# A change to a kernel

A Trainium2 kernel in raw Bass. Each change is traced through the code before it is run; then its result is given, and at the end why.

## The inputs

From the reference program:

~~~python
D_MODEL = 1024
BATCH = 1
SEQ = 256
DEPTH = 1
N_MEM = 256
D_FF = 2816
NORM_EPS = 1e-6
NEG_INF = -1e30
FORCE_SCORE = 1e4
NSA_HEADS = 8
NSA_GROUPS = 2
NSA_HPG = NSA_HEADS // NSA_GROUPS
NSA_HEAD_DIM = 64
CMP_BLOCK = 32
CMP_STRIDE = 16
CMP_HIDDEN = 256
SEL_BLOCK = 64
SEL_TOPK = 16
WINDOW = 512
WIN_QBLOCK = 128
SEL_QCHUNK = 16
REL_BUCKETS = 32
REL_MAX_DIST = 128
DN_HEADS = 4
DN_HEAD_DIM = 128
DN_CONV = 4
DN_CHUNK = 64
X_HEADS = 4
X_HEAD_DIM = 128
N_BRANCH = 3
NSA_Q = NSA_HEADS * NSA_HEAD_DIM
NSA_KV = NSA_GROUPS * NSA_HEAD_DIM
DN_W = DN_HEADS * DN_HEAD_DIM
X_W = X_HEADS * X_HEAD_DIM
IN_SPLITS = (NSA_Q, 6 * NSA_KV, 3 * NSA_HEADS, 3 * DN_W, DN_HEADS, DN_HEADS, DN_W, X_W)
IN_WIDTH = NSA_Q + 6 * NSA_KV + 3 * NSA_HEADS + 3 * DN_W + 2 * DN_HEADS + DN_W + X_W
DEPTH_2 = 2
D_CONV = D_MODEL // 2
D_POOL = D_MODEL // 2
CONV_K = 31
POOL_WINDOWS = (2, 4, 8, 16)
N_POOL_GROUPS = len(POOL_WINDOWS)
POOL_GROUP = D_POOL // N_POOL_GROUPS
N_BRANCHES = 2
def setup_inputs(seed=0):
    out = dict(first_inputs(seed))
    for name, value in second_inputs(seed + 1).items():
        if name != "x":
            out[name + "_2"] = value
    return out
def setup_inputs(seed=0):
    import zlib
    import numpy as np
    out = dict(_drawn_inputs(seed))
    spreads = {}
    factors = {'ffn1_pre_norm': 2.872,
     'ffn1_post_norm': 4.124,
     'cmp_pos_k': 8.0,
     'dn_out_norm': 3.703,
     'mem_norm': 8.0,
     'mix_post_norm': 4.019,
     'ffn2_pre_norm': 4.852,
     'ffn2_post_norm': 6.469,
     'mixer_norm_g_2': 5.493,
     'b_ada_2': 3.068,
     'conv_b_2': 8.0,
     'conv_ln_g_2': 8.0,
     'conv_ln_b_2': 8.0,
     'b_conv_out_2': 8.0,
     'pool_scale_2': 3.626,
     'ffn_norm_g_2': 3.329,
     'b_router_group_2': 8.0,
     'b_router_expert_2': 8.0}
    for name, (base, spread) in spreads.items():
        noise = np.random.default_rng([zlib.crc32(name.encode()), seed]).standard_normal(out[name].shape)
        drawn = base * np.exp(spread * noise) if base else spread * noise
        out[name] = jnp.asarray(drawn.astype(out[name].dtype))
    for name, factor in factors.items():
        out[name] = (out[name] * factor).astype(out[name].dtype)
    return out
~~~

## The kernel

This version passes the check below. Parts that the changes do not touch are left out, as marked.

~~~python
from contextlib import ExitStack
import numpy as np
import concourse.bass as bass
from concourse import mybir
from concourse.alu_op_type import AluOpType as ALU
F32 = mybir.dt.float32
F32R = mybir.dt.float32r
BF16 = mybir.dt.bfloat16
ACT = mybir.ActivationFunctionType
X_AXIS = mybir.AxisListType.X
P = 128
T = 256
# ... lines 13 to 21 left out
ADA_RING = 4
# ... lines 23 to 25 left out
CMP_BLOCK, CMP_STRIDE, CMP_HIDDEN = 32, 16, 256
NCMP = T // CMP_STRIDE - 1
# ... lines 28 to 71 left out
        for what, k in GU_D:
# ... lines 73 to 239 left out
SHARED = {
# ... lines 241 to 260 left out
    **shared("cmp_products", [(n, 1) for n in ("parts_mm", "cmp_mm", "cmp_scores", "pct_mm", "cmp_values")]),
# ... lines 262 to 287 left out
NORM_BANK = {k: 3 if k in (0, 5, 7, 10) else 0 for k in NARROW}
# ... lines 289 to 294 left out
def mixer_events(event):
# ... lines 296 to 338 left out
    event("scores", 0)
    fill(16)
    event("turn_parts", 0)
# ... lines 342 to 352 left out
    event("scores", 1)
# ... lines 354 to 358 left out
    event("cmp_values", 0)
    for g in range(1, 4):
        fill(40)
        if g < 3:
            event("scores", g + 1)
# ... lines 364 to 367 left out
            fill(8)
        event("values", g)
    event("out_low", 0)
    fill(TILE_UNITS * 24)
SPLIT_AT = {("q", 0): (), ("q", 1): (), ("w1", 3): (4,), ("q", 2): (5,), ("q", 3): (6,), ("memq", 0): (7,), ("memq", 1): (),
            ("w1", 7): (8,), ("memq", 2): (9,), ("memq", 3): (10,), ("gate", 0): (11, 12)}
def splits_at(n):
    stage, m, split = STREAM[n]
# ... lines 376 to 382 stand in the diff
        if what == "token":
            TOKEN_BANK[n] = 1 - (last[0] if open_bank[0] is None else open_bank[0])
            last[0] = TOKEN_BANK[n]
        elif what == "out_low":
            transposing[0] = False
        elif what == "stream":
            stage, m, _ = STREAM[n]
# ... lines 390 to 395 stand in the diff
                    FILL_BANK[n] = 1 - last[0]
                last[0] = FILL_BANK[n]
            held = not part[2] or (stage, m) == ("v", 0) or stage == "w1" and m % 4 < 3
# ... lines 399 to 404 stand in the diff
        def s(name):
            name = SHARED.get(name, (name, 0))[0]
            if name not in sems:
                sems[name] = ctx.enter_context(nc.semaphore(name))
            return sems[name]
        def after(name, count):
            return SHARED.get(name, (name, 0))[1] + count
        def sb(name, shape, dt=F32, where=ctx):
            return where.enter_context(nc.sbuf_tensor(name, shape, dt))
# ... lines 414 to 438 left out
        over_pair = sb("over_pair", [P, TILE])
        acts = ExitStack()
        ahi = sb("ahi", [P, 2, T], F32R, acts)
        alo = sb("alo", [P, 2, T], F32R, acts)
        acts.close()
        over_acts = sb("over_acts", [P, TILE])
        mod = sb("mod", [P, LAYERS * 48])
        c_act = sb("c_act", [P, D])
        gscale = sb("gscale", [P, LAYERS * 2 * DC])
        acc = ctx.enter_context(nc.psum_tensor("acc", [P, DC * T], F32))
        work = [ctx.enter_context(nc.psum_tensor(f"work{i}", [P, 512], F32)) for i in range(4)]
        acc_c = acc[:, :].rearrange("p (c t) -> p c t", t=T)
        def first_out(k):
            bank = (1, 2, 3, 0, 2, 1, 3, 1)[k]
            return acc[:, bank * 512:bank * 512 + T] if 3 <= k < 7 else work[bank][:, 0:T]
        def const(name):
            a, b = CONST[name]
            return lasting[:, a:b] if a < NLIVE else passing[:, a - NLIVE:b - NLIVE]
        def par(name):
            return params[:, PARAM[name][0]:PARAM[name][1]]
        def col(name, m):
            return params[:, PARAM[name][0] + m:PARAM[name][0] + m + 1]
        def spread(ap, shape, steps):
            return bass.AP(tensor=ap.tensor, offset=ap.offset, ap=[list(ap.ap[0])] + [[st, n] for st, n in zip(steps, shape)])
# ... lines 463 to 504 left out
        pt = flat_hf
        pcT = pt[:, 0:GROUPS * T].rearrange("p (g t) -> p g t", t=T)
# ... lines 507 to 555 left out
        EVAC = {}
        for r, (stage, what, _) in enumerate(STREAM):
            if stage.rstrip("01") in ("memk", "dn", "z", "dv", "q", "kv", "memq", "gate", "a", "p", "G") or (
                    (stage, what) in (("memv", 2), ("memv", 3), ("v", 1))):
                EVAC[r] = len(EVAC)
        def evacuated(eng, stage, m):
            eng.wait_ge(s("tile_evac"), EVAC[START[stage] + m] + 1)
# ... lines 563 to 577 left out
        def _(sp):
# ... lines 579 to 582 left out
            def load(r, i=None):
# ... lines 584 to 596 left out
                        sp.wait_ge(s("pe_tile"), START["a0"] if q is None else q + 1)
# ... lines 598 to 600 left out
                        sp.wait_ge(s("pe_tile"), START[f"conv{l}"] + 4)
                    else:
                        sp.wait_ge(s("pe_tile"), SPLITS[last_split(l, (slot - SIDE) % AHEAD)] + 1)
# ... lines 604 to 606 left out
                    sp.wait_ge(s("pe_tile"), along(q + 1, i, RING))
                turn = RING if l is not None else RAW
                src = wstream[r] if i is None else wstream[bass.ds(r + turn * i, 1)].rearrange("o p c -> (o p) c")
                sp.dma_start(tiles[slot][:], src).then_inc(s(landed(slot)), 16)
            def load_ada(a, i=None):
                if a >= ADA_RING:
                    sp.wait_ge(s("ada_done"), along(a - ADA_RING + 1, i, ADA_RING))
                src = ada_d[a] if i is None else ada_d[bass.ds(a + ADA_RING * i, 1)].rearrange("o p c -> (o p) c")
                sp.dma_start(ada_tiles[:, a % ADA_RING, :], src).then_inc(s(f"ada_loaded{a % ADA_RING}"), 16)
# ... lines 616 to 623 left out
            while r < len(STREAM):
                stage = STREAM[r][0]
                if stage in TILES_OF and r == START[stage] + RAW:
                    turns = (TILES_OF[stage] - RAW) // 6
                    first = ADA_AT.get(stage)
                    if first is not None:
                        if stage == "ffn2":
                            sp.wait_ge(s("pe_tile"), START["wout"])
# ... lines 632 to 655 left out
                else:
                    load(r)
                    for early in EARLY.get(r, ()):
# ... lines 659 to 665 left out
        def _(pool):
            pool.wait_ge(s("pe_tile"), 2)
            pool.dma_start(mem_in[:, :], mem_d.rearrange("p c t -> p (c t)")).then_inc(s("mem_loaded"), 16)
            pool.wait_ge(s("pe_tile"), 10)
# ... lines 670 to 679 left out
            for l in range(LAYERS):
                pool.wait_ge(s("flag_ready"), after("flag_ready", l + 1))
                with pool.If(pool.value_load(overflow[0:1, l:l + 1], min_val=0, max_val=1) > 0):
                    pool.wait_ge(s("pe_tile"), START[f"moe{l}"] + 6 * EXPERTS)
                    def unit(u, gu, d, i):
                        if u > 0:
                            pool.wait_ge(s(f"spare_free{l}"), along(u, i, 4))
                        half = slice(512 * (u % 2), 512 * (u % 2) + 512)
                        def tile(r):
                            at = START[f"moe{l}"] + r
                            src = wstream[at:at + 1, :, half] if i is None else wstream[bass.ds(at + 24 * i, 1), :, half]
                            return src.rearrange("o p c -> (o p) c")
# ... lines 692 to 699 left out
        def _(pe):
            reader = {}
            def claim(banks, name, count):
                for b in banks:
                    if b in reader:
                        pe.wait_ge(s(reader[b][0]), after(*reader[b]))
                    reader[b] = (name, count)
# ... lines 707 to 709 left out
            def wide_part(k, bank, j, n=DC, src=hf):
                if j == 0:
                    claim([bank], "norm_var", VARS[k])
                per = n // NORM_PARTS[k]
                pe.wait_ge(s("norm_sq"), NORM_AT[k] + j + 1)
                for m in range(j * per, (j + 1) * per):
                    mm = pe.matmul(work[bank][:, 0:T], ones, src[:, m, :], start=(m == 0), stop=(m == n - 1))
                if m == n - 1:
                    mm.then_inc(s("norm_sum"), 1)
            def wide_sum(k, bank, n=DC):
                for j in range(NORM_PARTS[k]):
                    wide_part(k, bank, j, n)
            def norm_part(k, j, added=None):
                bank = NORM_BANK[k]
                if j == 0:
                    claim([bank], *row_reader[k])
# ... lines 726 to 729 left out
                for m in (2 * j, 2 * j + 1):
                    for q in range(QT):
                        mm = pe.matmul(work[bank][:, q:q + 1], hf[:, m, q * P:(q + 1) * P], ones[:, 0:1],
# ... lines 733 to 735 left out
            def hold(bank, n):
                if bank in reader:
                    pe.wait_ge(s(reader[bank][0]), after(*reader[bank]))
                for _ in range(n):
                    pe.matmul(work[bank][:, :], zero[:, :], spread(zero[:, 0:1], (512,), (0,)), start=True, stop=True)
# ... lines 741 to 766 left out
            def halved_tiles(r, banks, part):
                for n in range(4):
                    h, l = tile_ready(r + n % 2)
                    for c in range(4 * (n // 2), 4 * (n // 2) + 4):
                        pe.wait_ge(s("h_ready"), DC * H_INDEX[part] + c + 1)
                        a = slice(c * P, (c + 1) * P)
# ... lines 773 to 775 left out
                        mm.then_inc(s("pe_tile"), 1)
            def first_tiles(r, banks, part):
                tiles = [tile_ready(r + n) for n in range(len(banks))]
                for c in range(DC):
                    pe.wait_ge(s("h_ready"), DC * H_INDEX[part] + c + 1)
                    a = slice(c * P, (c + 1) * P)
                    for bank, (h, l) in zip(banks, tiles):
                        mm = product(work[bank][:, 0:T], [((h[:, a], l[:, a]), (hhi[:, c, :], hlo[:, c, :]))],
                                     start=(c == 0), stop=(c == DC - 1))
                        if c == DC - 1:
                            mm.then_inc(s("pe_tile"), 1)
            def feature_tile(r, xh, xl, bank):
                h, l = tile_ready(r)
                claim([bank], "tile_evac", EVAC[r] + 1)
                if l is None:
                    for c in range(DC):
                        mm = pe.matmul(work[bank][:, 0:T], h[:, c * P:(c + 1) * P], hf[:, c, :],
                                       start=(c == 0), stop=(c == DC - 1))
                    mm.then_inc(s("pe_tile"), 1)
                    return
                for c in range(DC):
                    a = slice(c * P, (c + 1) * P)
                    mm = product(work[bank][:, 0:T], [((h[:, a], l[:, a]), (xh[:, c, :], xl[:, c, :]))],
                                 start=(c == 0), stop=(c == DC - 1))
                mm.then_inc(s("pe_tile"), 1)
            def memory_values(r, m):
                h, l = tile_ready(r)
                if m == 0:
                    for q in range(QT):
                        claim([2 + q], "tile_evac", EVAC[START["memv"] + 2 + q] + 1)
                for q in range(QT):
                    t = slice(q * P, (q + 1) * P)
# ... lines 808 to 810 left out
                mm.then_inc(s("pe_tile"), 1)
            def stream_part(r, a, b, last):
                stage, m, _ = STREAM[r]
                if a == 0:
                    tile_ready(r)
                    if stage == "w1" and m == 0:
                        pe.wait_ge(s("flat_ready"), 1)
                    if stage == "w1" and m % 4 == 0:
                        claim([FILL_BANK[r]], "hidden_part", m // 4 + 1)
# ... lines 820 to 825 stand in the diff
                if stage == "w1":
                    w = tiles[SLOT[r]]
                    for jj in range(a, b):
                        v, j = m // 4, 4 * (m % 4) + jj
                        mm = pe.matmul(bank[32 * jj:32 * jj + 30, 0:T], flat[:, v, j, :], w[:, jj * T:(jj + 1) * T],
                                       start=False, stop=False, skip_group_check=True)
                else:
                    h, l = whi[NUMBER[r] % AHEAD], wlo[NUMBER[r] % AHEAD]
                    for k in range(a, b):
                        if stage == "v":
                            q, c = k // 12, k % 12 // 3
                            t = slice(q * P, (q + 1) * P)
                            w = slice(c * T, (c + 1) * T)
                            x = ((hhi, hhi, hlo)[k % 3])[:, 4 * m + c, t]
                            mm = pe.matmul(bank[:, q * T:(q + 1) * T], x, ((h, l, h)[k % 3])[:, w],
# ... lines 841 to 847 stand in the diff
            def wide_tile(r, xh, xl, out, kc=4):
                h, l = tile_ready(r)
                for m in range(2):
                    mm = product(out[:, m * T:(m + 1) * T],
                                 [((h[:, c * T + m * P:c * T + (m + 1) * P], l[:, c * T + m * P:c * T + (m + 1) * P]),
                                   (xh[:, c, :], xl[:, c, :])) for c in range(kc)])
                mm.then_inc(s("pe_tile"), 1)
            def router_part(l, j):
# ... lines 856 to 865 left out
            def out_tiles(stage, ready, count, k, hold_last, hold_after, layer=None):
                for n in range(DC):
# ... lines 868 to 872 left out
                    for j in range(2):
                        for c in range(4):
                            if m2 == 0 and j == 0 and c % 2 == 0:
                                pe.wait_ge(s(ready), count + 2 * half + c // 2 + 1)
                            a = slice(c * T + j * P, c * T + (j + 1) * P)
# ... lines 878 to 880 left out
                    mm.then_inc(s("pe_tile"), 1)
# ... lines 882 to 894 left out
            def swiglu(stage, out_reader, out_count):
# ... lines 896 to 899 left out
                def step(r, what, f, i):
# ... lines 901 to 914 left out
                    if what == "d":
                        pe.wait_ge(s("act_ready"), along(base + f + 1, i, 4))
                        for m in range(DC):
                            c = slice(m * P, (m + 1) * P)
# ... lines 919 to 922 left out
                    else:
                        bank = work[2 * p + (what == "u")]
                        for c in range(DC):
                            mm = product(bank[:, 0:T], [((h[:, c * P:(c + 1) * P], l[:, c * P:(c + 1) * P]),
                                                         (hhi[:, c, :], hlo[:, c, :]))], start=(c == 0), stop=(c == DC - 1))
                    mm.then_inc(s("pe_tile"), 1)
# ... lines 929 to 967 left out
            def scores(g):
                if g == 0:
                    pe.wait_ge(s("tile_evac"), EVAC[START["gate"] - 1] + 1)
# ... lines 971 to 975 left out
                elif g == 1:
                    claim(["acc"], "sm_bias", 2)
                    for br in range(2):
                        for h in both_groups:
                            d = slice(DH * (h // HPG), DH * (h // HPG) + DH)
                            a = (br * HEADS + h) * P
                            mm = pe.matmul(acc[:, a:a + P], qT[d, h % HPG, 0:P], kvT[d, 2 + br, 0:P],
                                           start=True, stop=True)
                else:
                    claim(["acc"], "sm_bias", g + 1)
                    for h in both_groups:
                        d = slice(DH * (h // HPG), DH * (h // HPG) + DH)
                        mm = pe.matmul(acc_c[:, h, :], qT[d, h % HPG, P:T], kvT[d, g, :], start=True, stop=True)
                mm.then_inc(s("sm_scores"), 1)
            def transposes(g, r):
                if r % 2 == 0:
                    pe.wait_ge(s("sm_probs"), 2 * g + r // 2 + 1)
                claim([0], "pt_ready", 4 * g + r + 1)
                for b in range(4):
                    mm = pe.transpose(work[0][:, b * P:(b + 1) * P],
                                      soft[g % 2][:, (4 * r + b) * P:(4 * r + b + 1) * P], ident)
                mm.then_inc(s("pt_mm"), 1)
            def values(g):
                pe.wait_ge(s("pt_ready"), 4 * g + 4)
                if g == 0:
                    claim([2, 3], "olo_ready", 4)
                    for h in range(4):
                        for q in range(QT):
                            for k in range(QT):
                                b = ((4 * q + h) * 2 + k) * P
                                mm = pe.matmul(work[2 + h // 2][:, (h % 2) * T + q * P:(h % 2) * T + (q + 1) * P],
                                               vmem[:, k, h * P:(h + 1) * P], pt[:, b:b + P],
# ... lines 1008 to 1010 left out
                for n in range(16):
# ... lines 1012 to 1016 left out
                    mm = pe.matmul(out, vtok[:, k, br * P + DH * gr:br * P + DH * gr + DH], pt[:, u * P:(u + 1) * P],
# ... lines 1018 to 1020 left out
            def units(chunk):
                return [(4 * chunk + h, h, slice(chunk * P, (chunk + 1) * P)) for h in range(4)]
            def event(what, n, part=None):
# ... lines 1024 to 1071 left out
                elif what == "z":
# ... lines 1073 to 1076 left out
                    for u in range(8):
                        a = slice(u * P, (u + 1) * P)
                        mm = pe.matmul(acc[:, a], dn_b[:, a], dn_invT[:, a], start=True, stop=True)
                    mm.then_inc(s("dn_z_mm"), 1)
                elif what == "x":
# ... lines 1082 to 1084 left out
                    for u in range(8):
                        a = slice(u * P, (u + 1) * P)
# ... lines 1087 to 1089 left out
                    for u in range(8):
                        a = slice(u * P, (u + 1) * P)
                        mm = pe.matmul(acc[:, (8 + u) * P:(9 + u) * P], dn_z[:, a], dn_inv[:, a], start=True, stop=True)
                    mm.then_inc(s("dn_x_mm"), 1)
                elif what == "token":
                    if n == 2:
                        pe.wait_ge(s("dn_silu"), after("dn_silu", 3))
                    claim([TOKEN_BANK[n]], ("dn_ktok", "dn_vtok")[n // 2], n % 2 + 1)
                    for u, h, t in units(n % 2):
                        mm = pe.transpose(work[TOKEN_BANK[n]][:, h * P:(h + 1) * P], dnc[:, (4, 8)[n // 2] + h, t], ident)
                    mm.then_inc(s("dn_tok_mm"), 1)
                elif what == "vw":
# ... lines 1102 to 1105 left out
                    for h in range(4):
                        a, b = slice(h * P, (h + 1) * P), slice((4 + h) * P, (5 + h) * P)
# ... lines 1108 to 1110 left out
                elif what == "state":
                    pe.wait_ge(s("dn_vw"), after("dn_vw", 2))
                    claim([2], "dn_state", 1)
                    for h in range(4):
                        a = slice(h * P, (h + 1) * P)
                        mm = pe.matmul(work[2][:, a], dn_kd[:, a], dn_vn[:, a], start=True, stop=True)
                    mm.then_inc(s("dn_state_mm"), 1)
                elif what == "v1":
                    pe.wait_ge(s("dn_state"), after("dn_state", 1))
                    claim([3], "dn_v1", 1)
                    for h in range(4):
                        a, b = slice(h * P, (h + 1) * P), slice((4 + h) * P, (5 + h) * P)
# ... lines 1123 to 1125 left out
                elif what == "out":
                    pe.wait_ge(s("dn_v1"), after("dn_v1", 1))
                    claim(["acc"], "dn_scaled", 1)
                    for h in range(4):
                        a, b = slice(h * P, (h + 1) * P), slice((4 + h) * P, (5 + h) * P)
# ... lines 1131 to 1150 left out
                elif what == "scores":
                    scores(n)
                elif what == "turn_parts":
# ... lines 1154 to 1176 left out
                elif what == "cmp_scores":
                    pe.wait_ge(s("cmp_kv"), after("cmp_kv", 5))
                    claim(["acc"], "cmp_bias", 5)
                    for q in range(QT):
                        for h in both_groups:
                            d = slice(DH * (h // HPG), DH * (h // HPG) + DH)
# ... lines 1183 to 1200 left out
                elif what == "cmp_values":
# ... lines 1202 to 1207 left out
                    mm.then_inc(s("cmp_values"), 1)
# ... lines 1209 to 1222 left out
            for l in range(LAYERS):
# ... lines 1224 to 1228 left out
                for m in range(3):
                    claim([m], "tile_evac", EVAC[START[f"a{l}"] + m] + 1)
# ... lines 1231 to 1254 left out
                for m in range(DC):
                    a = slice(m * P, (m + 1) * P)
                    mm = product(acc_c[:, m, :], [((h[:, a], lo[:, a]), (phi[:, m // 2, :], plo[:, m // 2, :]))])
                mm.then_inc(s("pe_tile"), 1)
# ... lines 1259 to 1299 left out
                def event(what, p, k):
# ... lines 1301 to 1357 left out
                                mm.then_inc(s("pe_tile"), 1)
# ... lines 1359 to 1369 left out
                    elif what == "d":
# ... lines 1371 to 1376 left out
                        for e in range(4):
                            if e % 2 == 0:
                                w, _ = tile_ready(r + e // 2)
                            own = slice(SLOTS * e, SLOTS * e + SLOTS)
# ... lines 1381 to 1383 left out
                                mm.then_inc(s("pe_tile"), 1)
# ... lines 1385 to 1400 left out
                with pe.If(pe.value_load(overflow[0:1, l:l + 1], min_val=0, max_val=1) > 0):
# ... lines 1402 to 1406 left out
                    with pe.Fori(0, EXPERTS) as u:
# ... lines 1408 to 1412 left out
                        for bank in (2, 3):
                            for f in range(2):
                                for c in range(DC):
                                    w = gate2[:, 2 * c + bank - 2, f * P:(f + 1) * P]
                                    mm = pe.matmul(work[bank][:, f * T:(f + 1) * T], w, hf[:, c, :],
# ... lines 1418 to 1428 left out
        def _(act):
            done = [0, 0]
            def hi(n, i=None, turn=6):
                if n >= len(SPLITS):
                    return
                tile_loaded(act, SPLITS[n], i, turn)
                if n in SPLIT_AFTER:
                    act.wait_ge(s("pe_tile"), SPLIT_AFTER[n] + 1)
                elif n >= AHEAD:
                    act.wait_ge(s("pe_tile"), along(SPLITS[n - AHEAD] + 1, i, turn))
# ... lines 1439 to 1445 stand in the diff
                act.activation(out, src, func).then_inc(s("tile_evac"), 1)
                done[0] += 1
            def square(j, src):
                a = slice(j * 512, (j + 1) * 512)
                act.activation(flat_hf[:, a], src[:, a], ACT.Square).then_inc(s("norm_sq"), 1)
            def squares_x(update):
                for j in range(4):
                    act.wait_ge(s("x_ready"), 4 * (update - 1) + j + 1)
                    square(j, xflat)
# ... lines 1455 to 1459 left out
                        act.wait_ge(s("pe_tile"), end)
# ... lines 1461 to 1472 left out
            def high_h(part, chunks=range(DC)):
                for c in chunks:
                    act.wait_ge(s("hf_done"), DC * HF_INDEX[part] + c + 1)
                    act.activation(hhi[:, c, :], hf[:, c, :], ACT.Copy).then_inc(s("h_high"), 1)
# ... lines 1477 to 1483 left out
            def memory(at):
# ... lines 1485 to 1493 left out
                if at in MEM_HIGH:
                    j = MEM_HIGH.index(at)
                    act.wait_ge(s("mem_scaled"), after("mem_scaled", j + 1))
                    act.activation(memhi[:, 2 * j:2 * j + 2, :], hf[:, 2 * j:2 * j + 2, :], ACT.Copy
# ... lines 1498 to 1504 left out
                        act.wait_ge(s("pe_tile"), along(r + 1, i, 12))
# ... lines 1506 to 1542 left out
            for q in range(QT):
                act.wait_ge(s("pe_tile"), START["memv"] + 4)
                act.activation(vmem[:, q, :], work[2 + q][:, :], ACT.Copy).then_inc(s("tile_evac"), 1)
                done[0] += 1
            act.wait_ge(s("small_mm"), after("small_mm", 1))
            act.activation(small[:, :, 0:32], work[0][:, 0:64].rearrange("p (q f) -> p q f", q=QT), ACT.Copy
# ... lines 1549 to 1586 left out
            def exps(g):
# ... lines 1588 to 1591 left out
                for u in range(n):
                    src = acc if g == 0 else soft[g % 2]
                    a = act.activation(soft[g % 2][:, u * w:(u + 1) * w], src[:, u * w:(u + 1) * w], ACT.Exp,
# ... lines 1595 to 1597 left out
            def o_high(b, n):
                act.wait_ge(s("o_mm"), n)
                for j in range(2):
                    a = act.activation(ohi[:, b, 2 * j:2 * j + 2, :].rearrange("p c t -> p (c t)"),
                                       work[2 + j][:, :], ACT.Copy)
                    a.then_inc(s("o_high"), 1)
            def event(what, n, part=None):
                if what == "stream":
# ... lines 1606 to 1608 left out
                    if stage == "gate":
                        if m == 3:
                            act.wait_ge(s("dn_out"), after("dn_out", 1))
                        evac(n, gates[:, m, :], FILL_BANK[n])
                    if stage == "w1" and m % 4 == 3:
                        act.wait_ge(s("pe_tile"), n + 1)
                        act.activation(parts[m // 4][:, :], work[FILL_BANK[n]][:, 0:T], ACT.Copy
# ... lines 1616 to 1618 left out
                    if stage == "v" and m == 1:
                        act.wait_ge(s("pe_tile"), n + 1)
                        act.activation(vtok[:, :, :], work[FILL_BANK[n]][:, :].rearrange("p (q f) -> p q f", q=QT),
                                       ACT.Copy).then_inc(s("tile_evac"), 1)
                        done[0] += 1
                    elif stage in ("q", "kv", "memq"):
                        evac(n, {"q": qT, "kv": kvT, "memq": qmem}[stage][:, m, :], FILL_BANK[n])
# ... lines 1626 to 1639 left out
                elif what == "z":
                    act.wait_ge(s("dn_z_mm"), after("dn_z_mm", n))
                    act.activation(dn_z[:, :], acc[:, 0:8 * P], ACT.Copy).then_inc(s("dn_z"), 1)
                elif what == "token" and n >= 2:
                    act.wait_ge(s("dn_tok_mm"), n + 1)
                    for u in range(4 * (n - 2), 4 * (n - 2) + 4):
                        a = act.activation(dn_vb[:, u * P:(u + 1) * P], work[TOKEN_BANK[n]][:, (u % 4) * P:(u % 4 + 1) * P],
                                           ACT.Copy, scale=sm[:, 184 + u:185 + u])
                    a.then_inc(s("dn_vtok"), 1)
                elif what == "vw":
                    act.wait_ge(s("dn_vw_mm"), after("dn_vw_mm", 1))
                    act.activation(dn_vn[:, 0:4 * P], acc[:, 0:4 * P], ACT.Copy).then_inc(s("dn_vw"), 1)
                    act.activation(dn_w, acc[:, 4 * P:8 * P], ACT.Copy, scale=-1.0).then_inc(s("dn_vw"), 1)
                elif what == "state":
                    act.wait_ge(s("dn_state_mm"), after("dn_state_mm", 1))
                    act.activation(dn_s, work[2][:, :], ACT.Copy).then_inc(s("dn_state"), 1)
                elif what == "v1":
                    act.wait_ge(s("dn_v1_mm"), after("dn_v1_mm", 1))
                    act.activation(dn_vn[:, 4 * P:8 * P], work[3][:, :], ACT.Copy).then_inc(s("dn_v1"), 1)
                elif what == "out":
                    act.wait_ge(s("dn_o_mm"), after("dn_o_mm", 1))
                    act.activation(flat_hf[:, 0:4 * T], acc[:, 0:4 * T], ACT.Square).then_inc(s("dn_osq"), 1)
                elif what == "osum":
                    act.wait_ge(s("dn_ovar"), after("dn_ovar", 1))
                    act.activation(sm[:, 240:248], sm[:, 240:248], ACT.Sqrt).then_inc(s("dn_oroot"), 1)
                elif what == "hidden":
                    act.wait_ge(s("parts_mm"), after("parts_mm", 1))
                    for v in range(2):
                        a = T + 64 * v
# ... lines 1669 to 1675 stand in the diff
                    exps(n)
                elif what == "cmp_mm":
                    act.wait_ge(s("cmp_mm"), after("cmp_mm", 1))
                    act.wait_ge(s("att_pads"), 1)
                    act.activation(kcmp[:, 0:NCMP], work[0][:, 0:NCMP], ACT.Copy).then_inc(s("cmp_kv"), 1)
                    for j in range(HPG):
                        act.activation(vcmp[32 * j:32 * j + NCMP, :, j, :],
                                       work[0][32 * j:32 * j + NCMP, 64:64 + 2 * DH].rearrange("p (g d) -> p g d", d=DH),
                                       ACT.Copy).then_inc(s("cmp_kv"), 1)
                elif what == "cmp_scores":
                    act.wait_ge(s("cmp_centred"), 1)
                    act.activation(scmp[:, :, :].rearrange("p a b -> p (a b)"),
                                   scmp[:, :, :].rearrange("p a b -> p (a b)"), ACT.Exp).then_inc(s("cmp_exp"), 1)
                elif what == "cmp_turn":
                    act.wait_ge(s("pct_mm"), after("pct_mm", 1))
                    act.activation(pt[:, 0:512], work[0][:, :], ACT.Copy).then_inc(s("pct_ready"), 1)
                elif what == "transposes":
                    g, r = n
                    if g == 1 and r == 0:
                        act.wait_ge(s("cmp_values"), after("cmp_values", 1))
                    act.wait_ge(s("pt_mm"), 4 * g + r + 1)
                    act.activation(pt[:, r * 512:(r + 1) * 512], work[0][:, :], ACT.Copy).then_inc(s("pt_ready"), 1)
                elif what == "values" and n == 0:
                    o_high(2, 1)
                elif what == "out_low":
                    o_high(0, 2)
            mixer_events(event)
            for m in range(4):
                if m == 0:
                    evacuated(act, "gate", 23)
                g = gates[:, :, :].rearrange("p (b c) t -> p b c t", b=3)[:, :, 2 * m:2 * m + 2, :].rearrange(
                    "p b c t -> p b (c t)")
                act.activation(g, g, ACT.Sigmoid).then_inc(s("gate_open"), 1)
            for n in range(12):
                hi(NUMBER[START["branch"] + n] + AHEAD)
                if n % 3 == 2:
                    act.wait_ge(s("merged"), n // 3 + 1)
                    m = 2 * (n // 3)
                    act.activation(hhi[:, m:m + 2, :], hf[:, m:m + 2, :], ACT.Copy).then_inc(s("merged_high"), 1)
# ... lines 1715 to 1717 left out
                    act.wait_ge(s("pe_tile"), START["wout"] + m + 1)
# ... lines 1719 to 1731 left out
            for l in range(LAYERS):
# ... lines 1733 to 1746 left out
                for m in range(8):
# ... lines 1748 to 1751 left out
                    evac(r, (pair_a, pair_b)[m % 2][:, (m // 2) % 2, :], m % 4, (ACT.Copy, ACT.Sigmoid)[m % 2])
                for m in range(4):
                    evac(START[f"p{l}"] + m, ppad[:, m, 16:16 + T], m % 4)
                for m in range(16):
# ... lines 1756 to 1763 left out
                    if m == SPLIT_G:
# ... lines 1765 to 1770 left out
                        act.activation(yhi[:, :, :], yconv[:, :, :], ACT.Copy).then_inc(s("y_high"), 1)
                hi(NUMBER[START[f"pool{l}"]] + AHEAD)
                for m in range(4):
                    hi(NUMBER[START[f"conv{l}"] + m] + AHEAD)
                    act.wait_ge(s("mixed"), 4 * l + m + 1)
                    act.activation(hhi[:, 2 * m:2 * m + 2, :], hf[:, 2 * m:2 * m + 2, :], ACT.Copy
# ... lines 1777 to 1786 left out
                for b in range(4):
                    act.wait_ge(s("ht_mm"), 4 * l + b + 1)
                    act.activation(hhi[:, 2 * b:2 * b + 2, :].rearrange("p c t -> p (c t)"),
                                   acc[:, b * 512:(b + 1) * 512], ACT.Copy, scale=roots_of[:, 2 + b // 2:3 + b // 2]
# ... lines 1791 to 1794 left out
                def scaled_shifted(out, src, c):
                    g, b = (2 * l + 1) * DC + c, l * 48 + 3 * DC + c
                    return act.activation(out, src, ACT.Identity, bias=mod[:, b:b + 1], scale=gscale[:, g:g + 1])
                def event(what, p, k):
# ... lines 1799 to 1804 left out
                    elif what == "V":
                        act.wait_ge(s("selectT_mm"), base + p + 1)
                        act.activation(selectT[:, p, :], work[1][:, 0:T], ACT.Copy).then_inc(s("selectT_ready"), 1)
# ... lines 1808 to 1814 left out
                        act.wait_ge(s("pe_tile"), moe_tile(l, "gu", p, 15) + 1)
# ... lines 1816 to 1818 left out
                    elif what == "T":
                        act.wait_ge(s("turn_mm"), base + p + 1)
                        act.activation(pair_a[:, 1, :], work[1][:, T:2 * T], ACT.Copy).then_inc(s("act_turned"), 1)
                    elif what == "Y":
                        act.wait_ge(s("pe_tile"), moe_tile(l, "d", p, 4 * k + 3) + 1)
# ... lines 1824 to 1830 left out
                        act.activation(yshi[:, k * 512:(k + 1) * 512], work[2 + k][:, :], ACT.Copy,
# ... lines 1832 to 1846 left out
        def _(dve):
# ... lines 1848 to 1858 left out
            def variance(k, n, times=1.0, src=None):
                dve.wait_ge(s("norm_sum"), k + 1)
                dve.tensor_scalar(var[:], src if src is not None else work[0][:, 0:T], times ** 2 / n,
# ... lines 1862 to 1879 left out
            def scaled_chunk(m, src, gain):
                return dve.scalar_tensor_tensor(hf[:, m, :], src(m), gain(m), row_of[0], ALU.mult, ALU.mult)
            def scaled_pair(j, src, gain):
                scaled_chunk(2 * j, src, gain)
                return scaled_chunk(2 * j + 1, src, gain)
            def normalise(part, src, gain, between=None):
                for c in range(DC + 1):
                    if c < DC:
                        scaled_chunk(c, src, gain).then_inc(s("hf_done"), 1)
# ... lines 1889 to 1892 left out
            def modulated(part, src, scale):
                for c in range(DC + 2):
                    if c < DC:
                        scaled_chunk(c, src, scale).then_inc(s("scaled"), 1)
                    if part in H_INDEX and c > 1:
                        rest_chunk(part, c - 2)
            def memory(at):
                if at == MEM_SUM:
                    variance(1, D, src=work[3][:, 0:T])
# ... lines 1902 to 1912 left out
                if at in MEM_LOW:
                    j = MEM_LOW.index(at)
                    c = slice(2 * j, 2 * j + 2)
# ... lines 1916 to 1923 left out
            def add_branch(n, gain):
                for j in range(5):
                    if j < 4:
                        scaled_pair(j, lambda m: acc_c[:, m, :], gain).then_inc(s("branch_part"), 1)
                    if j > 0:
                        dve.wait_ge(s("branch_part"), 4 * n + j)
                        c = slice(2 * j - 2, 2 * j)
# ... lines 1931 to 2013 left out
            dve.wait_ge(s("tile_evac"), EVAC[START["memv"] + 3] + 1)
# ... lines 2015 to 2021 left out
            for stage, count in (("dn", 8), ("z", 4), ("dv", 4)):
                for m in range(count):
# ... lines 2024 to 2028 left out
                    src = convin[:, k % 3, :]
                    own(dve.tensor_scalar(dnc[:, k, :], src[:, 3:3 + T], col("dn_conv", 4 * k + 3), None, ALU.mult))
                    for i in range(3):
                        ins = dve.scalar_tensor_tensor(dnc[:, k, :], src[:, i:i + T], col("dn_conv", 4 * k + i),
# ... lines 2033 to 2043 left out
            def flatten():
                evacuated(dve, "kv", 1)
                halves = flat.rearrange("p v j (g c) -> p v j g c", g=GROUPS)
                for v in range(2):
                    for g in range(GROUPS):
                        for jp in range(2):
                            base = kvT[DH * g:DH * g + DH, v, jp:jp + 1]
                            src = spread(base, (16, NCMP), (2, CMP_STRIDE))
                            ins = dve.tensor_copy(halves[DH * jp:DH * jp + DH, v, :, g, :], src)
# ... lines 2053 to 2058 left out
            def maxima(g):
# ... lines 2060 to 2071 left out
                if g == 1:
                    for br in range(2):
                        a = slice(br * HEADS * P, (br + 1) * HEADS * P)
# ... lines 2075 to 2115 left out
            def event(what, n, part=None):
# ... lines 2117 to 2140 left out
                elif what == "products":
# ... lines 2142 to 2147 left out
                    for u in range(8):
                        a = slice(u * P, (u + 1) * P)
# ... lines 2150 to 2159 left out
                elif what == "turn":
                    dve.wait_ge(s("dn_turned"), after("dn_turned", 1))
                    for j in range(2):
                        a = slice(j * 512, (j + 1) * 512)
# ... lines 2164 to 2178 left out
                elif what == "x":
                    dve.wait_ge(s("dn_xT_mm"), after("dn_xT_mm", n))
                    for j in range(2):
                        a = slice(j * 512, (j + 1) * 512)
# ... lines 2183 to 2188 left out
                elif what == "token" and n < 2:
                    dve.wait_ge(s("dn_tok_mm"), n + 1)
                    dve.wait_ge(s("dn_scales"), after("dn_scales", 1))
                    bank = work[TOKEN_BANK[n]]
                    for u in range(4 * n, 4 * n + 4):
                        ins = dve.tensor_scalar(dn_kb[:, u * P:(u + 1) * P], bank[:, (u % 4) * P:(u % 4 + 1) * P],
                                                sm[:, 216 + u:217 + u], None, ALU.mult)
                        if n == 0:
                            ins = dve.tensor_scalar(dn_kd[:, u * P:(u + 1) * P], bank[:, (u % 4) * P:(u % 4 + 1) * P],
# ... lines 2198 to 2222 left out
                elif what == "scores":
# ... lines 2224 to 2257 left out
                elif what == "out_low":
# ... lines 2259 to 2281 left out
                dve.wait_ge(s("pe_tile"), r + 1)
# ... lines 2283 to 2315 left out
            for l in range(LAYERS):
# ... lines 2317 to 2367 left out
                def pooling(g):
                    w = WINDOWS[g]
                    src, reach = ppad[:, g, :], 1
                    bufs = [pair_a[:, :, :].rearrange("p f t -> p (f t)")[:, 0:16 + T],
                            pair_b[:, :, :].rearrange("p f t -> p (f t)")[:, 0:16 + T]]
                    while reach < w:
# ... lines 2374 to 2376 left out
                        own(dve.tensor_tensor(dst[:, a:16 + T], src[:, a:16 + T], src[:, a - reach:16 + T - reach],
                                              ALU.add))
                        src, reach = dst, 2 * reach
                    mean = rt[:, 0:T]
                    own(dve.tensor_scalar(mean, src[:, 16:16 + T], 1.0 / w, None, ALU.mult))
                    own(dve.tensor_tensor(mean[:, 0:16], src[:, 16:32], const("inv_count")[:, 16 * g:16 * g + 16], ALU.mult))
# ... lines 2383 to 2394 left out
                variance(k + 1, 512, src=work[1][:, 0:T])
# ... lines 2396 to 2405 left out
                dve.wait_ge(s("pe_tile"), START[f"pool{l}"] + 1)
                evacuated(dve, f"G{l}", 15)
                for m in range(4):
# ... lines 2409 to 2413 left out
                    dve.wait_ge(s("pe_tile"), START[f"conv{l}"] + m + 1)
# ... lines 2415 to 2420 left out
                    c = slice(2 * m, 2 * m + 2)
# ... lines 2422 to 2428 left out
                        dve.wait_ge(s("pe_tile"), START[f"wout{l}"] + m + 1)
# ... lines 2430 to 2443 left out
                for q in range(QT):
                    a = slice(36 * q, 36 * q + 36)
# ... lines 2446 to 2507 left out
                for q in range(QT):
                    ins = chosen(slice(0, 2), q)
# ... lines 2510 to 2536 left out
                def event(what, p, k):
# ... lines 2538 to 2541 left out
                    elif what == "rest":
                        if k == 0:
                            shares()
                        for q in range(QT):
                            ins = chosen(slice(2 * (k + 1), 2 * (k + 2)), q)
                        ins.then_inc(s("slots_ready"), 1)
                    elif what == "V":
                        dve.wait_ge(s("selectT_mm"), base + p + 1)
                        dve.wait_ge(s("selectT_ready"), base + p + 1)
                        for j in range(4):
                            rows = slice(SLOTS * j, SLOTS * j + SLOTS)
# ... lines 2553 to 2558 left out
                    elif what == "Y":
# ... lines 2560 to 2562 left out
                        c = slice(k * 512, (k + 1) * 512)
# ... lines 2564 to 2666 left out
def host_stream(a):
# ... lines 2668 to 2679 left out
    for r, (stage, m, _) in enumerate(STREAM):
        l = int(stage[-1]) if stage[-1] in "01" and stage not in ("ffn1", "w1") else 0
        name = stage.rstrip("01") if stage not in ("ffn1", "w1") else stage
        if name == "moe":
# ... lines 2684 to 2688 left out
            else:
                rows = slice(k * P, (k + 1) * P)
                out[r] = np.concatenate(np.concatenate([g[:, rows], u[:, rows]], axis=2), axis=1)
        elif name in ("ffn1", "ffn2"):
# ... lines 2693 to 2756 left out
~~~

## The check

Each version is built for the chip and then run in the instruction-level simulator with its race detector on. The run must end, and the outputs must be finite and agree with the reference within bounds. A version can fail by a data race, a semaphore race, a deadlock, NaN or inf, wrong values, a read of memory that it has not written, or a refusal by the build. The simulator fills memory that was never written with NaN and refuses most reads of bytes that still belong to an earlier tile. The race detector takes semaphore waits and drains, with what follows from them, as order. Queue order serves between TensorE's matmuls and transposes, except in the row-tile case below; on another engine it does not order a compute instruction's write after an earlier compute instruction's read, whatever the distance. It also counts as data races, when nothing orders them, two engines on one PSUM bank and 32-partition quadrant, reads included; two matmuls from different row tiles of one tiling mode into one bank and quadrant; and two Pool instructions in which different Q7 cores both read or both write the same 16 partitions, the cores being counted from each operand's start partition. A wait on an engine's compute instruction covers its earlier compute instructions. Most reads of SBUF or PSUM bytes last written under another tensor's name are refused, padding included.

## Change 1, to the kernel above

~~~diff
--- before.py
+++ after.py
@@ -376,7 +376,7 @@
     if (stage, m) in SPLIT_AT:
         return [NUMBER[START["q"]] + k for k in SPLIT_AT[(stage, m)]]
     return [NUMBER[n] + AHEAD] if split else []
-FILL_BANK, TOKEN_BANK = {}, {}
+FILL_BANK, TOKEN_BANK, GATE_HALF = {}, {}, {}
 def assign_banks():
     last, open_bank, transposing = [0], [None], [True]
     def event(what, n, part=None):
@@ -390,6 +390,7 @@
             if part[0] == 0:
                 if stage == "gate" and transposing[0]:
                     FILL_BANK[n] = 1
+                    GATE_HALF[n] = len(GATE_HALF) % 2
                 elif (stage, m) == ("v", 1) or stage == "w1" and m % 4:
                     FILL_BANK[n] = FILL_BANK[n - 1]
                 else:
@@ -399,6 +400,9 @@
             open_bank[0] = FILL_BANK[n] if held else None
     mixer_events(event)
 assign_banks()
+FIRST_HALVED = min(GATE_HALF)
+def fill_columns(n):
+    return slice(T * GATE_HALF.get(n, 0), T * GATE_HALF.get(n, 0) + T)
 def program(nc, wstream, ada_d, c_d, consts_d, params_d, x_d, mem_d, rows_d, out_d):
     with ExitStack() as ctx:
         sems = {}
@@ -820,6 +824,9 @@
                         clear([work[FILL_BANK[r]][:, :]])
                     elif (stage, m) == ("v", 0):
                         claim([FILL_BANK[r]], "tile_evac", EVAC[r + 1] + 1)
+                    elif r in GATE_HALF and r > FIRST_HALVED:
+                        pe.wait_ge(s("tile_evac"), EVAC[r] - 1)
+                        reader[FILL_BANK[r]] = ("tile_evac", EVAC[r] + 1)
                     elif stage not in ("w1", "v"):
                         claim([FILL_BANK[r]], "tile_evac", EVAC[r] + 1)
                 bank = work[FILL_BANK[r]]
@@ -841,7 +848,7 @@
                                            start=(m == 0 and k == 0), stop=(m == 1 and k == 23), skip_group_check=True)
                         else:
                             c = k // 3
-                            mm = pe.matmul(bank[:, 0:T], ((h, h, l)[k % 3])[:, c * P:(c + 1) * P],
+                            mm = pe.matmul(bank[:, fill_columns(r)], ((h, h, l)[k % 3])[:, c * P:(c + 1) * P],
                                            ((hhi, hlo, hhi)[k % 3])[:, c, :], start=(k == 0), stop=(k == 23))
                 if last:
                     mm.then_inc(s("pe_tile"), 1)
@@ -1439,7 +1446,7 @@
                 act.activation(whi[n % AHEAD][:], tiles[SLOT[SPLITS[n]]][:], ACT.Copy).then_inc(s("hi_done"), 1)
             def evac(r, out, bank, func=ACT.Copy):
                 act.wait_ge(s("pe_tile"), r + 1)
-                src = work[bank][:, 0:T]
+                src = work[bank][:, fill_columns(r)]
                 if len(out.shape) == 3:
                     src = src.rearrange("p (q f) -> p q f", q=QT)
                 assert EVAC[r] == done[0]
@@ -1669,7 +1676,7 @@
                         act.activation(hidden[:, v, :, :],
                                        work[0][:, a:a + 64].rearrange("p (m f) -> p m f", m=2)[:, :, 0:30], ACT.Silu
                                        ).then_inc(s("hidden_ready"), 1)
-                elif what == "scores" and n == 0:
+                elif what == "turn_parts":
                     act.wait_ge(s("dn_out"), after("dn_out", 1))
                     exps(0)
                 elif what == "probs" and n > 0:
~~~

### Trace

1. The hunks, in order.
   - `GATE_HALF` is a new host-side dict beside `FILL_BANK`.
   - `GATE_HALF[n] = len(GATE_HALF) % 2` gives gate tiles streamed while `transposing[0]` is true an alternating half of PSUM bank work[1].
   - `FIRST_HALVED` and `fill_columns(n)` map a tile to columns 0:256 or 256:512, and to 0:256 for tiles not in the dict.
   - In `stream_part`, halved gates after the first replace `claim` with a wait of `tile_evac >= EVAC[r] - 1`, and `reader` is written by hand.
   - The stream matmul writes `bank[:, fill_columns(r)]`.
   - `evac` on ScalarE reads `work[bank][:, fill_columns(r)]`.
   - ScalarE's `exps(0)`, with its `dn_out` wait, moves from event `("scores", 0)` to `("turn_parts", 0)`.

2. Table construction. `assign_banks` runs `mixer_events(event)` at import. Its branch is `if stage == "gate" and transposing[0]: FILL_BANK[n] = 1`, followed by the new line. The right-hand side of `GATE_HALF[n] = len(GATE_HALF) % 2` is evaluated before insertion, so the first gate gets 0, the second 1, the third 0. `part[0] == 0` holds once per tile, so no tile is numbered twice. After `out_low`, `transposing[0]` is False, so any gate opened later would alternate banks, use columns 0:T and take the ordinary `claim`. `min(GATE_HALF)` is the first gate, provided one streams before `out_low`. The `fill` calls of 16, 40, 40, 40 and several 8s between scores 0 and out_low make that so unless `fill` is unusual; its body is left out.

3. Shape and legality. A work bank is `[P, 512]` F32, one 2 KiB bank. Half 1 is columns 256:512, which is 256 fp32 values and stays in the bank. The ScalarE source has width 256 as before, and `gates[:, m, :]` is two-dimensional as an output, so the rearrange is not taken. Other callers of `evac`, such as `START[f"a{l}"]` or `p{l}` tiles, are not in the dict and still read 0:T. Nothing to refuse here.

4. Accumulation bits. Tile r in half 1 opens with `start=(k == 0)`. The Trainium skill's PSUM page says that a first matmul clears written-bits over the whole 2 KiB bank on the written quadrants, but clears no data. Would this destroy tile r-1's sum in half 0? Tile r-1's last matmul has `stop=(k == 23)` and precedes tile r on the TensorE queue; nothing accumulates onto half 0 afterwards, so its data survives. The values are not harmed.

5. Reuse of the same half. Tile r overwrites the half of tile r-2. `evac` asserts `EVAC[r] == done[0]` and increments once, so the evacuation of r-2 brings `tile_evac` to EVAC[r-2]+1. Gate numbers in EVAC are consecutive, making that EVAC[r]-1. With EVAC[gate 0]=e, gate 1 waits for e, satisfied before gate 0 is evacuated; gate 2 waits for e+1, gate 0 evacuated; gate 3 waits for e+2, gate 1 evacuated. The byte overlap within a half is closed by that wait.

6. Reads in the other half. Does tile r's write meet ScalarE's read of tile r-1? Take r = gate 1. TensorE finishes gate 0 with `mm.then_inc(s("pe_tile"), 1)`, then starts gate 1 once `tile_evac >= e`. ScalarE, having seen `pe_tile >= r`, runs `act.activation(out, src, func)` on work[1][:, 0:256] and makes `tile_evac` e+1 only on completion. Gate 1's matmuls write work[1][:, 256:512] with no wait for e+1. Both cover 128 partitions, hence all four quadrants of the same bank. The PSUM page states that two engines in one bank and quadrant collide even on disjoint columns, and the check counts that as a data race.

7. Could another wait order them? `tile_ready(r)` must see the split halves of tile r, and a wait on a ScalarE split covers that engine's earlier work. The printed splitting is ahead: `splits_at` gives `NUMBER[n] + AHEAD`, and `("gate", 0): (11, 12)` issues splits 11 and 12 at gate 0. The regular rule at gate 0 would yield its own number plus AHEAD, and gate 1 continues with its own plus AHEAD. As gate 0 already supplies 12, a contiguous sequence has NUMBER[gate 0] + AHEAD = 12. With q taking 0–3 and memq 4–7, gate 0 is 8, AHEAD is 4 and gate 1 is 9. Split 9 is issued at `("memq", 2)`, before gate 0's evacuation, so it does not cover that evacuation. Generally the split for r is issued around tile r-4, giving no order against evacuation r-1. The exact numbering is in left-out lines, but two splits at gate 0 alone exclude an AHEAD of 1.

8. Could an interleaved event order every pair? TensorE `transposes` claims bank 0 on `pt_ready`, a ScalarE increment, and `values` waits for `pt_ready`; these could order pairs whose boundary falls at them. But a gate tile is 24 matmuls, and `fill(40)` is longer than a tile if its unit is a matmul; three such calls run with no event inside the call as printed. A boundary inside one, where tile r-1 ends and r starts at once, has only the step 6 wait between them. In the earlier version `claim([FILL_BANK[r]], ...)` demanded EVAC[r-1]+1, which closed this; the new branch bypasses exactly that wait.

9. First halved gate and the bank's next user. Gate 0 still goes through `claim`. The manual `reader[1] = ("tile_evac", EVAC[r] + 1)` leaves the next ordinary claimer waiting for the last gate's evacuation, which covers the earlier one because ScalarE evacuates in order. That side holds.

10. The moved `exps(0)`. ScalarE now evacuates fill(16) tiles before waiting for `dn_out`. Is there a cycle? The evacuations depend on `pe_tile`, which TensorE reaches after its own `scores(0)` and fill. `dn_out` comes from earlier delta-net work and is already needed at gate `m == 3`. TensorE's `scores(1)` claims acc on `sm_bias` 2, downstream of `turn_parts`. The body of TensorE's `turn_parts` is left out; no printed line makes it depend on `exps(0)`.

11. Weighing. Indices, values and same-half reuse hold. The first thing expected to fail is TensorE writing one half of work[1] while ScalarE may still be reading the other half, with only `tile_evac >= EVAC[r] - 1` in force. This recurs through the halved gates on every schedule that the detector examines for order. The moved exponentials are a lesser, unproven risk. The forecast is a PSUM bank conflict reported as a data race.

Verdict before the run: it fails with a data race (chance of passing: 5 in 100).

### Result

The version failed with a data race.

~~~text
PsumBankConflict: PSUM bank conflict (core 0): PE WRITE(work1) and the earlier Activation READ(work1) both use PSUM bank 5, partitions 0-31, and nothing orders them: the earlier instruction is Activation instruction #246 and engine PE is only synchronized with Activation instructions through #245.
Prior Instruction I-12193 : ACT Activation wait:S[pe_tile]>=113 out=[dt.float32@gates_set:[[6144, 128], [1, 256]]] in=[dt.float32@work1_set:[[512, 128], [1, 256]], 0, 1, 0] func=ActivationFunctionType.Copy  update:S[tile_evac]++1
Current Instruction I-5192 :  PE Matmult wait:S[tile_evac]>=35 out=[dt.float32@work1_set+256:[[512, 128], [1, 256]]] in=[dt.float32r@hhi_set:[[2048, 128], [1, 256]], dt.float32r@whi1_set:[[1024, 128], [1, 128]]] start_tensor_calc=True stop_tensor_calc=False tile_size=(128, 128) tile_position=(0, 0) 
~~~

## Why change 1 failed

Another version passed the same check. Against the failing version (the hunks that bear on the fault; 3 others are left out):

~~~diff
--- before.py
+++ after.py
@@ -376,21 +376,20 @@
     if (stage, m) in SPLIT_AT:
         return [NUMBER[START["q"]] + k for k in SPLIT_AT[(stage, m)]]
     return [NUMBER[n] + AHEAD] if split else []
-FILL_BANK, TOKEN_BANK, GATE_HALF = {}, {}, {}
+FILL_BANK, TOKEN_BANK = {}, {}
 def assign_banks():
     last, open_bank, transposing = [0], [None], [True]
     def event(what, n, part=None):
         if what == "token":
             TOKEN_BANK[n] = 1 - (last[0] if open_bank[0] is None else open_bank[0])
             last[0] = TOKEN_BANK[n]
-        elif what == "out_low":
+        elif what == "cmp_values":
             transposing[0] = False
         elif what == "stream":
             stage, m, _ = STREAM[n]
             if part[0] == 0:
                 if stage == "gate" and transposing[0]:
                     FILL_BANK[n] = 1
-                    GATE_HALF[n] = len(GATE_HALF) % 2
                 elif (stage, m) == ("v", 1) or stage == "w1" and m % 4:
                     FILL_BANK[n] = FILL_BANK[n - 1]
                 else:
@@ -400,9 +399,6 @@
             open_bank[0] = FILL_BANK[n] if held else None
     mixer_events(event)
 assign_banks()
-FIRST_HALVED = min(GATE_HALF)
-def fill_columns(n):
-    return slice(T * GATE_HALF.get(n, 0), T * GATE_HALF.get(n, 0) + T)
 def program(nc, wstream, ada_d, c_d, consts_d, params_d, x_d, mem_d, rows_d, out_d):
     with ExitStack() as ctx:
         sems = {}
@@ -824,9 +822,6 @@
                         clear([work[FILL_BANK[r]][:, :]])
                     elif (stage, m) == ("v", 0):
                         claim([FILL_BANK[r]], "tile_evac", EVAC[r + 1] + 1)
-                    elif r in GATE_HALF and r > FIRST_HALVED:
-                        pe.wait_ge(s("tile_evac"), EVAC[r] - 1)
-                        reader[FILL_BANK[r]] = ("tile_evac", EVAC[r] + 1)
                     elif stage not in ("w1", "v"):
                         claim([FILL_BANK[r]], "tile_evac", EVAC[r] + 1)
                 bank = work[FILL_BANK[r]]
@@ -848,7 +843,7 @@
                                            start=(m == 0 and k == 0), stop=(m == 1 and k == 23), skip_group_check=True)
                         else:
                             c = k // 3
-                            mm = pe.matmul(bank[:, fill_columns(r)], ((h, h, l)[k % 3])[:, c * P:(c + 1) * P],
+                            mm = pe.matmul(bank[:, 0:T], ((h, h, l)[k % 3])[:, c * P:(c + 1) * P],
                                            ((hhi, hlo, hhi)[k % 3])[:, c, :], start=(k == 0), stop=(k == 23))
                 if last:
                     mm.then_inc(s("pe_tile"), 1)
@@ -1446,7 +1444,7 @@
                 act.activation(whi[n % AHEAD][:], tiles[SLOT[SPLITS[n]]][:], ACT.Copy).then_inc(s("hi_done"), 1)
             def evac(r, out, bank, func=ACT.Copy):
                 act.wait_ge(s("pe_tile"), r + 1)
-                src = work[bank][:, fill_columns(r)]
+                src = work[bank][:, 0:T]
                 if len(out.shape) == 3:
                     src = src.rearrange("p (q f) -> p q f", q=QT)
                 assert EVAC[r] == done[0]
~~~

The new branch in `stream_part` gives later halved gates `pe.wait_ge(s("tile_evac"), EVAC[r] - 1)` in place of `claim`.

In the message the read waits for `pe_tile` >= 113, so `evac` has r = 112. It reads columns 0:256 of `work1` into `gates` at offset 0 (the first gate, m = 0). The matmul writes `work1+256`, starts an accumulation and waits for `tile_evac` >= 35. Hence EVAC[113] = 36 and EVAC[112] = 35. Evacuation of tile 112 raises the count to 36, so a wait for 35 does not cover it: the message has PE synchronized only through Activation instruction #245, while the read is #246. ScalarE's read and TensorE's write are therefore unordered on bank 5.

The deciding rule, in the check's text and the Trainium skill's PSUM page, is that two engines conflict by bank and 32-partition quadrant, whatever the columns. Alternating halves of one bank separates bytes only.

The repair drops the special branch and `GATE_HALF`, and returns the matmul and `evac` to columns 0:T. It also ends the fixed use of bank 1 at `cmp_values` instead of `out_low`. Where gate 1 stays on bank 1, `claim` waits for the previous reader, EVAC[112] + 1 = 36, a real ordering and so a cure; on another bank the pair does not meet.

A chip could be harmed too: by that page accesses that overlap in time raise `PSUM_COLLISION` and mostly corrupt the read, disjoint columns included. No chip run of this kernel is shown.

The trace in hindsight. The forecast was right. Step 6 decided it, with the pair gate 0 and gate 1; the message gives its e as 35 and the missing count as 36. Step 7's finding that no split wait covers the evacuation is borne out, since PE is synchronized only through #245.

Step 10's "`scores(1)` claims acc on `sm_bias` 2" is false if it means that `scores(1)` waits for that count: `claim` waits for the reader recorded earlier, and `sm_bias` 2 is recorded for the next claimer.

Steps 7 and 8 leaned on left-out lines for tile numbering and the unit of `fill`; step 10 leaned on the hidden `turn_parts` body. Its doubt about the moved `exps(0)` stays open here: the printed hunks do not touch that move, but three hunks are left out.

To carry over. When a PSUM bank is split into column halves so that a matmul can fill one while another engine empties the other, check that the wait covers the latest read of the whole bank and quadrant, not only of the half being rewritten.
